# A change to a kernel

A Trainium2 kernel in raw Bass. Each change is traced through the code before it is run; then its result is given, and at the end why.

## The inputs

From the reference program:

~~~python
D_MODEL = 1024
BATCH = 1
SEQ = 256
DEPTH = 1
N_FOX_HEADS = 8
FOX_HEAD_DIM = 64
FOX_WIDTH = N_FOX_HEADS * FOX_HEAD_DIM
N_DIFF_HEADS = 4
DIFF_QK_DIM = 64
DIFF_V_DIM = 2 * DIFF_QK_DIM
DIFF_QK_WIDTH = N_DIFF_HEADS * 2 * DIFF_QK_DIM
DIFF_WIDTH = N_DIFF_HEADS * DIFF_V_DIM
MIX_WIDTH = FOX_WIDTH + DIFF_WIDTH
IN_SIZES = (FOX_WIDTH, FOX_WIDTH, FOX_WIDTH, N_FOX_HEADS,
            DIFF_QK_WIDTH, DIFF_QK_WIDTH, DIFF_WIDTH)
IN_WIDTH = sum(IN_SIZES)
IN_SPLITS = tuple(int(v) for v in np.cumsum(IN_SIZES)[:-1])
ROPE_THETA = 500000.0
ROPE_DIM = DIFF_QK_DIM // 4
D_FF = 2816
FFN_RESIDUAL_WEIGHT = 0.5
Q_BLOCK = 128
RMS_EPS = 1e-6
HG_HEADS = 8
HG_DK = 128
HG_DV = 128
HG_WIDTH = HG_HEADS * HG_DK
HG_CHUNK = 64
AT_HEADS = 8
AT_DH = 128
AT_WIDTH = AT_HEADS * AT_DH
MOBA_BLOCK = 256
MOBA_TOPK = 3
Q_CHUNK = 16
REL_BUCKETS = 32
REL_MAX_DIST = 128
D_FF_2 = -(-8 * D_MODEL // (3 * 256)) * 256
N_BRANCH = 2
NORM_EPS = 1e-6
IN_COLS = sum(IN_SIZES_2)
def setup_inputs(seed=0):
    out = dict(first_inputs(seed))
    for name, value in second_inputs(seed + 1).items():
        if name != "x":
            out[name + "_2"] = value
    return out
def setup_inputs(seed=0):
    import zlib
    import numpy as np
    out = dict(_drawn_inputs(seed))
    spreads = {}
    factors = {'ffn1_post_g': 3.858,
     'mix_post_g': 3.547,
     'fox_forget_b': 8.0,
     'diff_lambda_q1': 8.0,
     'diff_subln_g': 4.626,
     'ffn2_pre_g': 5.476,
     'ffn2_post_g': 7.928,
     'attn_norm_g_2': 5.625,
     'hg_out_norm_g_2': 8.0,
     'q_norm_g_2': 8.0,
     'k_norm_g_2': 8.0,
     'rel_bias_table_2': 5.003,
     'ffn_norm_g_2': 5.363}
    for name, (base, spread) in spreads.items():
        noise = np.random.default_rng([zlib.crc32(name.encode()), seed]).standard_normal(out[name].shape)
        drawn = base * np.exp(spread * noise) if base else spread * noise
        out[name] = __import__('jax').numpy.asarray(drawn.astype(out[name].dtype))
    for name, factor in factors.items():
        out[name] = (out[name] * factor).astype(out[name].dtype)
    return out
~~~

## The kernel

This version passes the check below. Parts that the changes do not touch are left out, as marked.

~~~python
from contextlib import ExitStack
import numpy as np
import concourse.bass as bass
from concourse import mybir
F32 = mybir.dt.float32
F32R = mybir.dt.float32r
BF16 = mybir.dt.bfloat16
U8 = mybir.dt.uint8
ALU = mybir.AluOpType
ACT = mybir.ActivationFunctionType
AX = mybir.AxisListType.X
P = 128
S = 256
TT = S // P
D = 1024
KT = D // P
# ... lines 17 to 19 left out
BLK = 512
# ... lines 21 to 25 left out
REL_BUCKETS, REL_MAX_DIST = 32, 128
# ... lines 27 to 48 left out
T_FFN1, T_WIN, T_WOUT, T_FFN2, T_WIN2, T_WHG, T_WAT, T_WOUT2, T_FFN3 = range(9)
TURN_AFTER = {T_WOUT: N_WOUT, T_WOUT2: N_WAT}
BY_TILE, BY_HALF = [(0, 0), (0, 1), (1, 0), (1, 1)], [(0, 0), (1, 0), (0, 1), (1, 1)]
DIFF_ONLY = [(0, 1), (1, 1)]
FILLS = [DIFF_ONLY if u == T_WOUT else BY_HALF if u in (T_FFN1, T_WOUT2) else BY_TILE for u in range(9)]
C_ID, C_TRI, C_ONES, C_MASK, C_COS, C_SIN, C_SAME = 0, 128, 256, 384, 512, 528, 544
C_END = 608
# ... lines 56 to 71 left out
G_TURN, G_QG, G_KG, G_GAM, G_END = 0, 72, 73, 74, 90
def constants():
# ... lines 74 to 85 left out
    lv = np.zeros((P, N_RADIX, QN), np.float32)
    for r, m in enumerate(RADIX):
        for i, (at, n) in enumerate(((QX, 3 * m), (QY, 2 * m), (QZ, m))):
            of_block = (np.arange(n * HALF // (4 * m)) // n)[None, :]
            lv[:, r, at:at + of_block.size] = (row % HALF // (4 * m) == of_block) & (row // m % 4 == i)
    dist = 255 - np.arange(S)
    exact = REL_BUCKETS // 2
    nf = np.maximum(dist, 1).astype(np.float32)
    large = exact + (np.log(nf / exact) / np.log(REL_MAX_DIST / exact) * (REL_BUCKETS - exact)).astype(np.int32)
    bucket = np.where(dist < exact, dist, np.minimum(large, REL_BUCKETS - 1))
    hot = (np.arange(REL_BUCKETS)[:, None] == bucket[None, :]).astype(np.float32)
    return c, lv, hot
# ... lines 98 to 104 stand in the diff
            return ctx.enter_context(nc.sbuf_tensor(name, shape, dt))
        def sem(name):
            return ctx.enter_context(nc.semaphore(name))
        level = sb("level", [P, N_RADIX, QN], U8)
# ... lines 109 to 111 left out
        x = sb("x", [P, TT, D])
# ... lines 113 to 115 left out
        act_in = sb("act_in", [P, KT, 2, S], F32R)
        act_hi, act_lo = act_in[:, :, 0, :], act_in[:, :, 1, :]
        xs = sb("xs", [P, TT, D])
        tmp = sb("tmp", [P, 2, BLK])
        junk = sb("junk", [P, D], BF16)
# ... lines 121 to 123 left out
        proj = sb("proj", [P, TT, PROJ])
# ... lines 125 to 135 left out
        idn, cols, rest = fixed[:, 0:P], fixed[:, P:P + G_END], fixed[:, P + G_END:P + G_END + C_END - P]
# ... lines 137 to 139 left out
        hot, rel = bias_parts[:, 0:S], bias_parts[:, S:S + 8]
# ... lines 141 to 155 left out
        acc = ctx.enter_context(nc.psum_tensor("acc", [P, TT, 2, BLK], F32))
        gu = ctx.enter_context(nc.psum_tensor("gu", [P, TT, BLK], F32))
        tp = ctx.enter_context(nc.psum_tensor("tp", [P, 2, BLK], F32))
        def block_banks(g):
            b = g - 6
            if b < 6:
                return [gu, acc[:, 0, :, :], acc[:, 1, :, :], acc[:, 0, :, :], tp, acc[:, 0, :, :]][g] if b < 0 else \
                    [gu, acc[:, 0, :, :], acc[:, 1, :, :]][b % 3]
            return [gu, tp][b % 2] if b < 14 else [acc[:, 0, :, :], tp][b % 2]
        def evac_n(g):
            return g + 1 - (4 if g > 7 else 0)
        def head_banks(n):
            return [acc[:, 1, :, :], gu, acc[:, 0, :, :], acc[:, 1, :, :], gu, acc[:, 0, :, :], acc[:, 1, :, :], tp][n]
        def head_places(tile, at, i):
            return tile[:, :, at + i * P:at + (i + 1) * P]
        FORMER = {3: 1, 5: 3, 14: 12, 15: 13, 16: 14, 17: 15, 18: 16, 19: 17, 21: 19, 22: 20, 23: 21}
        def right_of(ap, m):
# ... lines 173 to 181 stand in the diff
        hi_ready, lo_ready, piece_used = sem("hi_ready"), sem("lo_ready"), sem("piece_used")
        row_product, row_copied, row_padded = sem("row_product"), sem("row_copied"), sem("row_padded")
        row_out, rows_spread, bias_in, post_in = sem("row_out"), sem("rows_spread"), sem("bias_in"), sem("post_in")
        dve_setup, act_setup = sem("dve_setup"), sem("act_setup")
        src_ready, turn_full, turn_scaled = sem("src_ready"), sem("turn_full"), sem("turn_scaled")
        act_hi_ready, act_lo_ready = sem("act_hi_ready"), sem("act_lo_ready")
        row_sums, head_squares, head_sums = sem("row_sums"), sem("head_squares"), sem("head_sums")
# ... lines 189 to 299 left out
        decay_rows = xs[0:8, 1, 0:S]
        decay_rest = [xs[0:8, 1, (n + 1) * S:(n + 2) * S] for n in range(2)]
        decay_words = xs[0:8, 0, 0:3 * P]
        decay_parts = heads(decay_words.bitcast(BF16), 3)
        aug_words = [heads(proj[:, t, FOX_AUG:FOX_AUG + 4 * P], 4) for t in range(TT)]
        aug_q, aug_k = (heads(proj[:, t, FOX_AUG:FOX_AUG + 4 * P].bitcast(BF16), 4) for t in range(TT))
        def fill_bank(u, i):
            if u == T_WOUT:
                return gu[:, i, :]
# ... lines 309 to 324 stand in the diff
            return [a[:, 4 * h:4 * h + 4, t * P:(t + 1) * P] for a in (act_hi, act_lo)]
        X_TURNS = [T_FFN1, T_WIN, T_FFN2, T_WIN2, T_FFN3]
        def last_hT(h, t):
            return h[:, 2 * t:2 * t + 2, P:2 * P]
        gate, row = tmp[:, 0, :].rearrange("p (a n) -> p a n", a=2), tmp[:, 1, 0:S]
        turned_rstd, turned_hid = acc[:, 1, 0, 0:S], acc[:, 1, 1, :].rearrange("p (a n) -> p a n", a=2)
        head_sums_at, head_row = k_sb, q_sb[:, 0, :]
# ... lines 332 to 338 stand in the diff
            return [place[:, a, :] for place in turned_place(u, t, j)]
        POST = 58
        norms = []
        for name in ("pre0", "post0", "pre1", "diff", "post1", "pre2", "post2", "pre3", "moba_q", "moba_k", "hg",
# ... lines 343 to 347 left out
            else:
                norms += [(name, t, 10 + 8 * t, 8, 1 / 128) if name == "hg" else
                          (name, t, t + (POST if name[:4] == "post" else 0), 1, 1 / D) for t in range(TT)]
# ... lines 351 to 364 left out
        def await_bank(engine, m, t, b):
# ... lines 366 to 368 left out
            else:
                engine.wait_ge(piece_used, ACC_AFTER[m] - 1 + b)
# ... lines 371 to 391 left out
        def _(sp):
            def load(k, r, parts):
                if k in (N_FFN2, N_FFN2 + 1):
                    sp.wait_ge(pv_done, 4)
                    sp.wait_ge(hi_ready, k - RING + 1)
                elif k >= RING:
                    sp.wait_ge(lo_ready, k - RING + 1 + 3 * r)
                for dst, src in parts:
                    sp.dma_start(dst, src).then_inc(raw_in[k % RING], 16)
            def gate_up(f, k, r, c, j):
                dst = raw_place(k).rearrange("p (k n) -> p k n", k=4)
                load(k, r, [(dst[:, :, w * FC:(w + 1) * FC],
                             m.rearrange("(k p) n -> p k n", p=P)[:, 4 * j:4 * j + 4, bass.ds(c * FC, FC)])
                            for w, m in enumerate((wg_d[f], wu_d[f]))])
            def gate_or_up(w, k, r, c):
                dst = raw[:, k % RING, :].rearrange("p (k n) -> p k n", k=KT)
                load(k, r, [(dst[:, 4 * a:4 * a + 4, :],
                             w.rearrange("(k p) n -> p k n", p=P)[:, 4 * a:4 * a + 4, bass.ds(c * FC, FC)])
                            for a in range(2)])
# ... lines 411 to 419 stand in the diff
                    sp.dma_start(dst[:, 2 * a:2 * a + 2, w * FC:(w + 1) * FC],
# ... lines 421 to 434 stand in the diff
                else:
                    for j in range(2):
# ... lines 437 to 442 stand in the diff
                with sp.Fori(2, NC - 1) as c:
                    gate_or_up(wg_d[f], n0 + 5, c - 2, c)
                    down(f, n0 + 6, c - 2, c - 1)
                    gate_or_up(wu_d[f], n0 + 7, c - 2, c)
# ... lines 447 to 463 left out
            def post_gain(m):
                if m:
                    sp.wait_ge(x_half, 2 * TT * m)
                else:
                    sp.wait_ge(dve_setup, 1)
                sp.dma_start(post[:, :], post_d[m:m + 1, :].to_broadcast([P, D])).then_inc(post_in, 16)
# ... lines 470 to 490 left out
            for t in range(TT):
                for b in range(2):
                    for c in range(2 if t and b else 1):
                        sp.wait_ge(x_half, bank_n(4, t, b) + c)
                        at = slice(b * BLK + c * S, b * BLK + (c + 1) * S) if t and b else slice(b * BLK, (b + 1) * BLK)
                        sp.dma_start(out_d[t * P:(t + 1) * P, at], x[:, t, at]).then_inc(out_in, 16)
            sp.wait_ge(out_in, 16 * (2 * TT + 1))
        @block.tensor
        def _(pe):
# ... lines 500 to 505 left out
            def half(k, r, banks, j, t, u=None, tiles=range(4), first_j=0, after_first=None):
                if t == 0 and tiles[0] == 0:
                    pe.wait_ge(lo_ready, k + 1 + 3 * r)
# ... lines 509 to 514 left out
                if t and tiles[-1] == 3:
                    mm.then_inc(piece_used, 1)
# ... lines 517 to 520 left out
            def block_half(n0, g0, h, tiles=range(4)):
# ... lines 522 to 530 left out
                half(n0 + h // 2, 0, block_banks(g), h // 2 % 2, h % 2, tiles=tiles)
# ... lines 532 to 534 left out
            def turn_by_rows(banks, a, src):
                for n in range(2):
                    at = slice(64 * n, 64 * n + 64)
                    mm = pe.transpose(banks[:, n, 64 * a:64 * a + 64], src[at, :], idn[at, at])
                return mm
# ... lines 540 to 546 stand in the diff
                mm.then_inc(turn_full, 1)
            def fills(u, src, *which):
                for i in which:
                    fill(u, i, src)
            def filled(u, n):
                pe.wait_ge(act_lo_ready, turn_n(u) + n)
            def from_x(t, k):
                return x[:, t, k * P:(k + 1) * P]
            def turn_x_half(u, i):
                pe.wait_ge(x_half, 4 * (X_TURNS.index(u) - 1) + i + 1)
                fill(u, i, from_x)
            def warm_up(n):
                for _ in range(n):
# ... lines 560 to 578 stand in the diff
                    pe.matmul(gu[:, t, :], hi, w_hi, start=j == 0 and a == 0, stop=False)
                    pe.matmul(gu[:, t, :], lo, w_hi, start=False, stop=False)
                    if rests is not None:
# ... lines 582 to 624 stand in the diff
                filled(u, 2)
                half(n0 + 1, 0, banks, 1, 0, tiles=[0])
                if u == T_FFN3:
                    half(n0 + 1, 0, banks, 1, 0, tiles=[1, 2], after_first=lambda: turn_x_half(u, 2))
                else:
                    turn_x_half(u, 2)
                    half(n0 + 1, 0, banks, 1, 0, tiles=[1, 2])
                turn_x_half(u, 3)
                mm = half(n0 + 1, 0, banks, 1, 0, tiles=[3])
                if u in (T_FFN2, T_FFN3):
                    mm.then_inc(gu_first, 1)
                filled(u, 3)
# ... lines 637 to 641 left out
            def ffn(f, n0, u_next):
# ... lines 643 to 659 left out
                def features(k, r, banks):
                    pe.wait_ge(lo_ready if k != n0 + 2 else hi_ready, k + 1 + 3 * r)
# ... lines 662 to 666 left out
                    if k == n0 + 2:
                        pe.wait_ge(lo_ready, k + 1)
                    for a in range(2):
# ... lines 670 to 672 left out
                        mm.then_inc(piece_used if a else block_full, 1)
                def down(k, r, hT, first, t, ends=False):
                    if t == 0:
                        pe.wait_ge(lo_ready, k + 1 + 3 * r)
# ... lines 677 to 682 left out
                    if t:
                        mm.then_inc(piece_used, 1)
                def last_down(k, t):
                    if t == 0:
                        pe.wait_ge(lo_ready, k + 1)
                    w_hi, w_lo = (w.rearrange("p (k n) -> p k n", k=2) for w in split_weights(k))
                    for b in range(2):
                        if t and b and u_next is None:
                            for c in range(2):
# ... lines 692 to 695 left out
                                mm.then_inc(piece_used if c else last_part, 1)
                            return
                        for a in range(2):
                            mm = three(acc[:, t, b, :], *of_last(a, t), w_hi[:, a, b * BLK:(b + 1) * BLK],
                                       w_lo[:, a, b * BLK:(b + 1) * BLK], start=False, stop=a == 1)
                            if a:
                                mm.then_inc(piece_used if t and b else acc_bank, 1)
# ... lines 703 to 727 left out
                half(k + 1, 0, tp, 1, 0).then_inc(gu_first, 1)
# ... lines 729 to 748 left out
            def scores(p):
# ... lines 750 to 760 left out
                if p == 5:
                    pe.wait_ge(turn_scaled, scaled_n(turn_n(T_WOUT) + 1))
# ... lines 763 to 915 left out
            def two_heads(n):
# ... lines 917 to 924 left out
                pe.wait_ge(lo_ready, k + 1)
# ... lines 926 to 930 left out
                for a in range(2):
# ... lines 932 to 934 left out
                    mm.then_inc(piece_used if a else head_full, 1)
# ... lines 936 to 1020 left out
            pe.matmul(tp[:, 1, P:S], f[1], tri, start=False, stop=True).then_inc(decay_sum, 1)
# ... lines 1022 to 1030 left out
            half(N_WOUT + 2, 0, wout_banks(0), 0, 0, tiles=[3], first_j=1).then_inc(acc_bank, 1)
# ... lines 1032 to 1108 left out
            for b in range(2):
                half(N_WOUT2 + 2 + b, 0, acc[:, :, b, :], 1, 0, T_WOUT2).then_inc(acc_bank, 1)
# ... lines 1111 to 1119 left out
        def _(act):
            def hi(k, r=0):
                act.wait_ge(raw_in[k % RING], landed(k, r))
                if isinstance(r, int) and k >= RING and k not in EXTRA:
                    act.wait_ge(piece_used, slot_former(k) + 1 + 3 * r)
                elif k >= RING and k not in EXTRA:
                    act.wait_ge(piece_used, k - RING + 1 + 3 * r)
                act.activation(split_weights(k)[0], raw_place(k), ACT.Copy).then_inc(hi_ready, 1)
            def fills(u, *which):
                if u in TURN_AFTER:
                    act.wait_ge(piece_used, TURN_AFTER[u])
                for i in which:
                    f = turn_n(u) + i
                    act.wait_ge(turn_scaled, scaled_n(f))
                    act.activation(turned_place(u, *FILLS[u][i])[0], heads(tmp[:, f % 2, :], 4), ACT.Copy)\
                       .then_inc(act_hi_ready, 1)
            def x_sums(m, t):
# ... lines 1137 to 1144 stand in the diff
            def acc_sums(m, t, b):
                await_bank(act, m, t, b)
                act.wait_ge(row_sums, row_n(f"post{m}", t, b) - 1)
                at = POST + 2 * t + b
# ... lines 1149 to 1169 left out
            def ffn(f, n0, n1):
                h0, s0, t0 = 2 * f * NC, 2 * f * (NC - 2), f * (2 * NC - 1)
                def edge_silu(k, c, t):
                    if t == 0:
                        act.wait_ge(gu_first, 2 * f + (2 if c else 1))
                    else:
                        act.wait_ge(piece_used, k + 1)
                    if f or c:
                        act.wait_ge(h_ready, h0 + 2 * c - 1 + t)
                    act.activation(sil[:, t, :], (tp if c else gu)[:, t, 0:FC], ACT.Silu, scale=rstd[:, t:t + 1])                       .then_inc(sil_ready, 1)
                def silu(c, a):
                    act.wait_ge(gate_scaled, s0 + 2 * c - 1 + a)
                    act.wait_ge(h_ready, h0 + 2 * c - 1 + a)
                    act.activation(sil[:, a, :], gate[:, a, :], ACT.Silu).then_inc(sil_ready, 1)
                def hidden(c, a):
                    act.wait_ge(h_ready, h0 + 2 * c + 1 + a)
                    act.activation(hT_hi[:, a, :], hid[:, a, :], ACT.Copy).then_inc(hT_hi_ready, 1)
# ... lines 1187 to 1197 left out
                act.activation(row, turned_rstd, ACT.Copy).then_inc(rstd_row, 1)
                act.wait_ge(hT_full, 3 * f + 1)
                act.activation(hT_hi[:, :, :], turned_hid, ACT.Copy).then_inc(hT_hi_ready, 1)
# ... lines 1201 to 1204 left out
                act.wait_ge(piece_used, n0 + 5)
# ... lines 1206 to 1222 left out
                for t in range(TT):
# ... lines 1224 to 1226 left out
                    act.activation(last_hT(act_hi, t), heads(gu[:, t, 0:S], 2), ACT.Copy).then_inc(hT_hi_ready, 1)
            def evac(g, used, dst):
                act.wait_ge(piece_used, used)
# ... lines 1230 to 1243 left out
            def q_out(p):
                kind, i = pair(p)
                act.wait_ge(qkT_full, p + 1)
                if kind == 1:
                    act.activation(q_sb[:, 0, :], turned[:, 0, 0:S], ACT.Copy, scale=FOX_SCALE).then_inc(qT_ready, 1)
                elif kind == 0:
                    act.activation(fox_q[:, i, :], turned[:, 0, 0:S], ACT.Copy, scale=FOX_SCALE).then_inc(qT_ready, 1)
                else:
                    act.activation(q_sb[:, :, :], heads(turned[:, 0, :], 2), ACT.Copy,
                                   scale=cols[:, G_QG:G_QG + 1]).then_inc(qT_ready, 1)
# ... lines 1254 to 1276 left out
            def fox_hi(p):
                act.wait_ge(o_out, p + 1)
                act.activation(heads(act_hi[:, p - 4, :], 2), fox_scaled(p), ACT.Copy).then_inc(fox_hi_ready, 1)
            def weights_out(p):
# ... lines 1281 to 1285 left out
                act.activation(to[:, 0, 0:n], turned[:, 0, 0:n], ACT.Copy).then_inc(pT_a, 1)
            def diff_and_fox():
                def first_out(p):
# ... lines 1289 to 1291 left out
                    act.activation(proj[:, 0, MIX + BLK + p * P:MIX + BLK + (p + 1) * P], o_place(p, 0, 0), ACT.Copy,
                                   scale=rden[:, n + 2:n + 3]).then_inc(o_first, 1)
# ... lines 1294 to 1347 left out
            def rounded_out(p):
                act.wait_ge(pv_done, p + 1)
                act.activation(attn_hi(p - 8), heads(gu[:, 0, :], 2), ACT.Copy).then_inc(attn_hi_ready, 1)
# ... lines 1351 to 1376 left out
            def load_table(n, function):
                act.activation(warm[:, n:n + 1], mhalf[:, 0:1], function)
            def first_hi(j, a, n):
                cut = slice(a * BLK, (a + n) * BLK)
# ... lines 1381 to 1397 stand in the diff
                act.dma_start(row_d, proj[0:8, 0, 0:TOEP]).then_inc(row_out, 16)
                act.wait_ge(tail_in, 16 * 3)
                act.activation(fgw_split[:, :, 0, :], fgw[:, :, :], ACT.Copy).then_inc(act_setup, 1)
            act.dma_start(fixed[:, 0:G_END + P], fixed_d[:, 0:G_END + P]).then_inc(head_in, 16)
# ... lines 1402 to 1424 stand in the diff
                          row_d.rearrange("(o h) n -> o h n", o=1).to_broadcast([P, 8, TOEP])).then_inc(rows_spread, 16)
            norms_between(0, T_WIN, N_WIN)
            act.wait_ge(rstd_ready, norm_n("pre1", 0))
            for h in range(4):
# ... lines 1429 to 1434 left out
            act.activation(lf[:, 3, :, :], lf[:, 2, :, :], ACT.Exp, scale=-1.0).then_inc(gate_log, 1)
# ... lines 1436 to 1452 left out
            act.activation(head_row, tp[:, 0, 0:S], ACT.Copy).then_inc(rstd_row, 1)
            for n in range(HG_PIECES):
                hi(N_WIN2 + 7 + n)
                if n < 4:
                    for i in (2 * n, 2 * n + 1):
# ... lines 1458 to 1460 left out
                        act.activation(head_places(proj, HF, i), z, ACT.Sigmoid, scale=-1.0).then_inc(hg_sig, 1)
            h = HG_FIRST + HG_LEAD
            def along(h):
                after(N_WIN2, 6, h)
                if h in MOBA_Q_SQUARES:
# ... lines 1466 to 1471 left out
                    act.activation(xs[:, t, :], proj[:, t, AQ:AQ + D], ACT.Square).then_inc(head_squares, 1)
# ... lines 1473 to 1520 left out
            for t in range(TT):
                act.wait_ge(head_sums, head_n("moba_q", t))
                act.activation(xs[:, t, :], proj[:, t, AK:AK + D], ACT.Square).then_inc(head_squares, 1)
# ... lines 1524 to 1530 left out
            for t in range(TT):
                after(N_WIN2, 6, h + 3 + t)
                act.activation(proj[:, t, HF:HF + D], proj[:, t, HG:HG + D], ACT.Sigmoid).then_inc(hg_gate, 1)
# ... lines 1534 to 1544 left out
            for t in range(TT):
                act.activation(proj[:, t, G0:G0 + 2 * D], proj[:, t, G0:G0 + 2 * D], ACT.Sigmoid).then_inc(merge_gates, 1)
# ... lines 1547 to 1561 left out
        def _(pool):
# ... lines 1563 to 1587 left out
            def ffn(f):
                h0, s0 = 2 * f * NC, 2 * f * (NC - 2)
                pool.wait_ge(rstd_row, rstd_rows(f))
                with pool.Fori(1, NC - 1) as c:
                    for a in range(2):
                        pool.wait_ge(gate_sum, s0 + 2 * c - 1 + a)
                        pool.tensor_tensor(gate[:, a, :], gate[:, a, :], row, ALU.mult).then_inc(gate_scaled, 1)
# ... lines 1595 to 1680 left out
        def _(dve):
# ... lines 1682 to 1686 left out
            def lo(k, r=0):
                dve.wait_ge(hi_ready, k + 1 + 3 * r)
                w_hi, w_lo = split_weights(k)
                dve.tensor_tensor(w_lo, raw_place(k), w_hi.bitcast(F32), ALU.subtract).then_inc(lo_ready, 1)
            def half_lo(k, b):
                dve.wait_ge(hi_ready, k + 1)
# ... lines 1693 to 1695 left out
                if b:
                    ins.then_inc(lo_ready, 1)
            def tiles_lo(k, a, n):
                dve.wait_ge(hi_ready, k + 1)
# ... lines 1700 to 1702 left out
                if a + n == 4:
                    ins.then_inc(lo_ready, 1)
            def fill_scaled(u, i):
                f = turn_n(u) + i
                dve.wait_ge(turn_full, f + 1)
                if f >= 2:
                    dve.wait_ge(act_lo_ready, f - 1)
                at = G_TURN + 8 * u + 4 * FILLS[u][i][1]
                dve.tensor_tensor(heads(tmp[:, f % 2, :], 4), heads(fill_bank(u, i), 4),
                                  per(cols[:, at:at + 4], P), ALU.mult).then_inc(turn_scaled, 1)
            def fill_rest(u, i):
                f = turn_n(u) + i
                dve.wait_ge(act_hi_ready, f + 1)
                hi, rest = turned_place(u, *FILLS[u][i])
                dve.tensor_tensor(rest, heads(tmp[:, f % 2, :], 4), hi.bitcast(F32), ALU.subtract)\
                   .then_inc(act_lo_ready, 1)
            def fills(u, *which):
                for first in which[::2]:
                    for i in (first, first + 1):
                        fill_scaled(u, i)
                    for i in (first, first + 1):
                        fill_rest(u, i)
# ... lines 1725 to 1749 left out
            def residual(j, t, b):
                await_bank(dve, j, t, b)
                dve.tensor_tensor(columns(x, t, b), columns(x, t, b), acc[:, t, b, :], ALU.add).then_inc(x_half, 1)
# ... lines 1753 to 1785 left out
            def ffn(f, n0, n1):
                h0, s0, t0 = 2 * f * NC, 2 * f * (NC - 2), f * (2 * NC - 1)
                def product(c, t):
                    dve.wait_ge(sil_ready, h0 + 2 * c + t + 1)
                    if f and not c:
                        dve.wait_ge(hT_full, 3 * f)
                    if c:
                        dve.wait_ge(hT_lo_ready, t0 + 2 * c - 1)
                    dve.scalar_tensor_tensor(out=hid[:, t, :], in0=(tp if c else gu)[:, t, FC:2 * FC], scalar=rstd[:, t:t + 1],
                                             in1=sil[:, t, :], op0=ALU.mult, op1=ALU.mult).then_inc(h_ready, 1)
                def gate_parts(k, r, c, a):
                    if a:
                        dve.wait_ge(piece_used, k + 1 + 3 * r)
                    else:
                        dve.wait_ge(block_full, s0 + 2 * c - 1)
                    dve.tensor_reduce(gate[:, a, :], tp[:, a, :].rearrange("p (two n) -> p n two", two=2), AX, ALU.add)                       .then_inc(gate_sum, 1)
                def up_parts(k, r, c, a):
                    if a:
                        dve.wait_ge(piece_used, k + 1 + 3 * r)
                    else:
                        dve.wait_ge(block_full, s0 + 2 * c)
                    dve.tensor_reduce(hid[:, a, :], gu[:, a, :].rearrange("p (two n) -> p n two", two=2), AX, ALU.add)                       .then_inc(up_sum, 1)
# ... lines 1808 to 1810 left out
                def hidden(c, a):
                    dve.wait_ge(hT_hi_ready, t0 + 2 * c + a)
                    dve.tensor_tensor(hT_lo[:, a, :], hid[:, a, :], hT_hi[:, a, :].bitcast(F32), ALU.subtract).then_inc(hT_lo_ready, 1)
# ... lines 1814 to 1820 left out
                dve.tensor_tensor(hT_lo[:, :, :], turned_hid, hT_hi[:, :, :].bitcast(F32), ALU.subtract)                   .then_inc(hT_lo_ready, 1)
# ... lines 1822 to 1845 left out
                for t in range(TT):
                    dve.wait_ge(hT_hi_ready, t0 + 2 * NC - 2 + t)
                    dve.tensor_tensor(last_hT(act_lo, t), heads(gu[:, t, 0:S], 2), last_hT(act_hi, t).bitcast(F32),
                                      ALU.subtract).then_inc(hT_lo_ready, 1)
            def evac(g, used, dst):
                dve.wait_ge(piece_used, used)
# ... lines 1852 to 1945 left out
            def fox_lo(p):
                dve.wait_ge(fox_hi_ready, p - 3)
                dve.tensor_tensor(heads(act_lo[:, p - 4, :], 2), fox_scaled(p), heads(act_hi[:, p - 4, :].bitcast(F32), 2),
                                  ALU.subtract).then_inc(fox_lo_ready, 1)
# ... lines 1950 to 2075 left out
            def first_lo(j, a, n):
                cut = slice(a * BLK, (a + n) * BLK)
                if a + n == 4:
                    dve.wait_ge(hi_ready, j + 1)
                else:
                    dve.wait_ge(part_hi, a + 1 if j == 0 else 4)
# ... lines 2082 to 2097 stand in the diff
                dve.tensor_copy(id16[:, :], idn)
                dve.tensor_copy(mask16[:, :], mask)
                dve.tensor_copy(level[:, :, :].rearrange("p l n -> p (l n)"), post[:, 0:N_RADIX * QN])
                dve.wait_ge(act_setup, 1)
                dve.tensor_tensor(fgw_split[:, :, 1, :], fgw[:, :, :], fgw_split[:, :, 0, :].bitcast(F32), ALU.subtract)\
                   .then_inc(dve_setup, 1)
                g = cols[:, G_TURN + 8 * T_WOUT + 4:G_TURN + 8 * T_WOUT + 8]
                link(dve.tensor_scalar(g, g, 1.0 - LAM_INIT, None, ALU.mult))
# ... lines 2106 to 2126 stand in the diff
            dve.wait_ge(rstd_ready, norm_n("pre1", 1))
            dve.wait_ge(row_out, 16)
            for h in range(4):
                after(N_WIN, 0, h)
            dve.wait_ge(gate_rows, 1)
            dve.tensor_copy(tmp[0:16, 1, 0:S], tp[0:16, 0, 0:S]).then_inc(gate_copied, 1)
            g0, g1 = cols[:, G_GAM:G_GAM + 8], cols[:, G_GAM + 8:G_GAM + 16]
            link(dve.tensor_tensor(lb[:, 0, :], g0, g1, ALU.max))
            dve.tensor_tensor(lb[:, 1, :], g0, lb[:, 0, :], ALU.subtract)
            dve.tensor_tensor(lb[:, 2, :], g1, lb[:, 0, :], ALU.subtract).then_inc(lb_in, 1)
# ... lines 2137 to 2161 left out
            dve.scalar_tensor_tensor(out=lf[:, 0, :, :], in0=lf[:, 1, :, :], scalar=0.0, in1=lf[:, 4, :, :],
                                     op0=ALU.min, op1=ALU.subtract).then_inc(log_f_ready, 1)
            for h in range(4, 11):
                after(N_WIN, 0, h)
                if h == 9:
                    dve.wait_ge(decay_sum, 1)
                    dve.tensor_copy(decay_rows, tp[0:8, 1, 0:S]).then_inc(aug_ready, 1)
# ... lines 2169 to 2179 left out
            def summed(i):
                n, a = i // 2, i % 2
                if a:
                    dve.wait_ge(piece_used, N_WIN2 + 5 + n)
# ... lines 2184 to 2240 left out
            def decay_keys(r, t):
# ... lines 2242 to 2250 left out
                dve.tensor_tensor(k[:, :, 2, :], k[:, :, 2, :], f[:, :, 3:4].to_broadcast([P, D // (4 * m), m]), ALU.mult)                   .then_inc(hg_k, 1)
# ... lines 2252 to 2280 left out
            def square_sums(name, t):
                dve.wait_ge(head_squares, head_n(name, t) - head_n("diff", 3))
                at = {"moba_q": 26, "moba_k": 42, "hg": 10}[name] + 8 * t
                dve.tensor_reduce(sums[:, at:at + 8], heads(xs[:, t, :], 8), AX, ALU.add).then_inc(head_sums, 1)
# ... lines 2285 to 2288 left out
            for t in range(TT):
                dve.wait_ge(hg_q0, 8)
                dve.wait_ge(hg_f, 8)
                dve.tensor_tensor(decayed(t), proj[:, t, HQ:HQ + D], xs[:, t, :], ALU.mult).then_inc(hg_q, 1)
# ... lines 2293 to 2351 left out
            def merge_hg(b):
                dve.wait_ge(piece_used, N_WHG + 2 + 2 * b)
                dve.wait_ge(merge_gates, TT)
                for t in range(TT):
                    total, gate = (proj[:, t, col + b * BLK:col + (b + 1) * BLK] for col in (HI, G0))
                    dve.tensor_tensor(total, acc[:, t, b, :], gate, ALU.mult).then_inc(merged, 1)
            def merge_at(b):
                dve.wait_ge(piece_used, N_WAT + 2 + 2 * b)
                s = slice(b * BLK, (b + 1) * BLK)
                gate, total = proj[:, :, G1:G1 + D][:, :, s], proj[:, :, HI:HI + D][:, :, s]
                link(dve.tensor_tensor(gate, (gu, tp)[b][:, :, :], gate, ALU.mult))
                dve.wait_ge(merged, TT * (b + 1))
                dve.tensor_tensor(total, total, gate, ALU.add).then_inc(src_ready, 1)
# ... lines 2365 to 2383 left out
            dve.wait_ge(piece_used, N_END - 1)
# ... lines 2385 to 2388 left out
            dve.tensor_tensor(last[:, 0:S], last[:, 0:S], gu[:, 0, 0:S], ALU.add).then_inc(x_half, 1)
            dve.wait_ge(piece_used, N_END)
            dve.tensor_tensor(last[:, S:BLK], last[:, S:BLK], gu[:, 1, 0:S], ALU.add).then_inc(x_half, 1)
def kernel(**inputs):
    import concourse.bacc as bacc
    from concourse.bass_utils import run_bass_kernel_spmd
    def of(name, *shape):
        return np.ascontiguousarray(np.asarray(inputs[name]).reshape(shape))
    const, lv, hot_np = constants()
    one = np.ones((P, 8), np.float32)
    def by_feature(name):
        return of(name, KT, P).T
    def of_head(name, times):
        return np.repeat(of(name, P, 1), times, axis=1)
    packed_cols = np.concatenate([
        by_feature("ffn1_pre_g"), by_feature("mix_pre_g"),
        one[:, 0:4], of_head("diff_subln_g", 4),
        by_feature("ffn2_pre_g"), by_feature("attn_norm_g_2"), of_head("hg_out_norm_g_2", 8), one, one,
        by_feature("ffn_norm_g_2"), of("q_norm_g_2", P, 1), of("k_norm_g_2", P, 1),
        of("hg_lb_gamma_2", 2, KT, P).transpose(2, 0, 1).reshape(P, 16)], axis=1)
# ... lines 2409 to 2415 stand in the diff
        for what, name in zip(("gate", "up"), names):
            arrays[f"{what}{f}"] = of(name, D, D_FF)
        arrays[f"down{f}"] = of(names[2], D_FF, D)
    arrays["w_in"] = of("w_in", D, 3080)
    arrays["w_out"] = of("w_out", D, D)
    arrays["w_in_2"] = of("w_in_2", D, PROJ)
    for name in ("w_branch_hg_2", "w_branch_attn_2", "w_out_2"):
        arrays[name] = of(name, D, D)
    arrays["fixed"] = np.concatenate([const[:, 0:P], packed_cols, const[:, P:]], axis=1)
    arrays["packed_rows"] = np.ascontiguousarray(packed_rows)
    arrays["post_gains"] = np.concatenate([of(n, 1, D) for n in ("ffn1_post_g", "mix_post_g", "ffn2_post_g")], axis=0)
    arrays["bias_parts"] = np.concatenate([hot_np, of("rel_bias_table_2", REL_BUCKETS, 8)], axis=1)
    arrays["level_masks"] = lv.reshape(P, -1)
    nc = bacc.Bacc("TRN2", target_bir_lowering=False, num_devices=1)
    d = {n: nc.dram_tensor("in_" + n, a.shape, mybir.dt.from_np(a.dtype), kind="ExternalInput").ap() for n, a in arrays.items()}
# ... lines 2431 to 2437 stand in the diff
    r = run_bass_kernel_spmd(nc, [{"in_" + n: a for n, a in arrays.items()}], core_ids=[0])
    return r.results[0]["out"].reshape(1, S, D)
~~~

## The check

Each version is built for the chip and then run in the instruction-level simulator with its race detector on. The run must end, and the outputs must be finite and agree with the reference within bounds. A version can fail by a data race, a semaphore race, a deadlock, NaN or inf, wrong values, a read of memory that it has not written, or a refusal by the build. The simulator fills memory that was never written with NaN and refuses most reads of bytes that still belong to an earlier tile.

## Change 1, to the kernel above

~~~diff
--- before.py
+++ after.py
@@ -98,7 +98,7 @@
 def per(ap, m):
     n = ap.shape[1]
     return ap.rearrange("p (k o) -> p k o", o=1).to_broadcast([ap.shape[0], n, m])
-def build(nc, x_d, wg_d, wu_d, wd_d, win_d, wout_d, win2_d, whg_d, wat_d, wout2_d,
+def build(nc, x_d, x_turned_d, wg_d, wu_d, wd_d, win_d, wout_d, win2_d, whg_d, wat_d, wout2_d,
           fixed_d, rows_d, post_d, bias_parts_d, level_d, out_d, row_d, skew_d):
     with ExitStack() as ctx:
         def sb(name, shape, dt=F32):
@@ -173,9 +173,10 @@
             return ap.rearrange("p (b two m) -> p b two m", two=2, m=m)[:, :, 1, :]
         def heads(ap, n):
             return ap.rearrange("p (h n) -> p h n", h=n)
-        x_in = [sem(f"x_in{i}") for i in range(2 * TT)]
+        x_in = [sem(f"x_in{t}") for t in range(TT)]
+        turned_in = [sem(f"turned_in{i}") for i in range(KT // 2)]
         part_in = [sem(f"part_in{i}") for i in range(4)]
-        tile_turned, tile_hi, tile_lo = sem("tile_turned"), sem("tile_hi"), sem("tile_lo")
+        tile_hi, tile_lo = sem("tile_hi"), sem("tile_lo")
         part_hi, part_lo, warm_ready, fixed_in = sem("part_hi"), sem("part_lo"), sem("warm_ready"), sem("fixed_in")
         head_in, bias_parts_in, tail_in = sem("head_in"), sem("bias_parts_in"), sem("tail_in")
         raw_in = [sem(f"raw_in{s}") for s in range(RING)]
@@ -309,16 +310,12 @@
             return {T_FFN2: acc[:, 1, :, :], T_WHG: acc[:, 1, :, :], T_WOUT2: gu}.get(u, tp)[:, i % 2, :]
         def rows_joined(banks):
             return banks.rearrange("p two (a m) -> p a two m", m=64)
-        def first_bank(i, a):
-            return tp[:, a, 0:P] if i and a < 2 else acc[:, (a - 2 * i) // 2, a % 2, 0:P]
-        def first_place(i, a):
-            t, h = FILLS[T_FFN1][i]
-            return [x[:, 4 * h + a, t * P:(t + 1) * P] for x in (act_hi, act_lo)]
-        def first_gain(i, a):
-            at = G_TURN + 4 * FILLS[T_FFN1][i][1] + a
+        x_turned = xs[:, :, :].rearrange("p t d -> p (t d)").rearrange("p (k n) -> p k n", k=KT)
+        def first_gain(k):
+            at = G_TURN + 8 * T_FFN1 + k
             return cols[:, at:at + 1]
         def scaled_n(f):
-            return f - 1
+            return f + 1
         def turned_place(u, t, h):
             if u in (T_WHG, T_WOUT2):
                 return [heads(proj_rounded[:, t, col + h * BLK:col + (h + 1) * BLK], 4) for col in (HF, HG)]
@@ -332,7 +329,7 @@
         def rstd_rows(f):
             return f + 1 if f < 2 else f + 2
         def turn_n(u):
-            return 4 * u - (4 if u > T_WAT else 0) - (2 if u > T_WOUT else 0)
+            return 4 * (u - 1) - (4 if u > T_WAT else 0) - (2 if u > T_WOUT else 0)
         def stationary(u, t, j, a):
             if u == T_WAT:
                 return [place(2 * j + a // 2)[:, a % 2, t * P:(t + 1) * P] for place in (attn_hi, attn_lo)]
@@ -411,9 +408,10 @@
             def down(f, k, r, c):
                 dst = raw[:, k % RING, :].rearrange("p (k n) -> p k n", k=2)
                 load(k, r, [(dst[:, w, :], wd_d[f][bass.ds(c * FC + w * P, P), :]) for w in range(2)])
-            def x_part(t, h):
-                sp.dma_start(x[:, t, h * BLK:(h + 1) * BLK], x_d[t * P:(t + 1) * P, h * BLK:(h + 1) * BLK])\
-                  .then_inc(x_in[2 * t + h], 16)
+            def x_tile(t):
+                sp.dma_start(x[:, t, :], x_d[t * P:(t + 1) * P, :]).then_inc(x_in[t], 16)
+            def turned_part(i):
+                sp.dma_start(x_turned[:, 2 * i:2 * i + 2, :], x_turned_d[:, 2 * i:2 * i + 2, :]).then_inc(turned_in[i], 16)
             def half_piece(j, a):
                 dst = raw[:, j, :].rearrange("p (k n) -> p k n", k=4)
                 for w, m in enumerate((wg_d[0], wu_d[0])):
@@ -421,14 +419,10 @@
                                  m.rearrange("(k p) n -> p k n", p=P)[:, 4 * j + 2 * a:4 * j + 2 * a + 2, 0:FC])\
                       .then_inc(part_in[2 * j + a], 16)
             def first_pieces():
-                x_part(0, 0)
-                half_piece(0, 0)
-                x_part(1, 0)
-                half_piece(0, 1)
-                x_part(0, 1)
-                half_piece(1, 0)
-                x_part(1, 1)
-                half_piece(1, 1)
+                for j in range(2):
+                    for a in range(2):
+                        turned_part(2 * j + a)
+                        half_piece(j, a)
             def ffn(f, n0):
                 if f == 0:
                     first_pieces()
@@ -437,6 +431,8 @@
                         gate_up(f, n0 + j, 0, 0, j)
                 gate_or_up(wg_d[f], n0 + 2, 0, 1)
                 if f == 0:
+                    for t in range(TT):
+                        x_tile(t)
                     sp.dma_start(fixed[:, G_END + P:], fixed_d[:, G_END + P:]).then_inc(fixed_in, 16)
                 gate_or_up(wu_d[f], n0 + 3, 0, 1)
                 down(f, n0 + 4, 0, 0)
@@ -540,7 +536,7 @@
             def fill(u, i, src):
                 t, h = FILLS[u][i]
                 f = turn_n(u) + i
-                if f >= 4:
+                if f >= 2:
                     pe.wait_ge(turn_scaled, scaled_n(f - 2))
                 for a in range(4):
                     mm = pe.transpose(fill_bank(u, i)[:, a * P:(a + 1) * P], src(t, 4 * h + a), idn)
@@ -560,19 +556,6 @@
                     pe.matmul(gu[:, 1, :], junk[:, 0:P], junk[:, 0:BLK], start=True, stop=True)
             def first_block():
                 u = T_FFN1
-                def turn(i):
-                    t, h = FILLS[u][i]
-                    pe.wait_ge(x_in[2 * t + h], 16)
-                    if i >= 2:
-                        fill(u, i, from_x)
-                        return
-                    for a in range(4):
-                        if i and a == 2:
-                            pe.wait_ge(tile_lo, 2)
-                        mm = pe.transpose(first_bank(i, a), from_x(t, 4 * h + a), idn)
-                        if a < 3:
-                            mm.then_inc(tile_turned, 1)
-                    mm.then_inc(turn_full, 1)
                 def product(j, t, a, rests=None):
                     w_hi, w_lo = (w.rearrange("p (k n) -> p k n", k=4)[:, a, :] for w in split_weights(j))
                     hi, lo = (place[:, a, :] for place in turned_place(u, t, j))
@@ -582,43 +565,32 @@
                         pe.wait_ge(*rests)
                     return pe.matmul(gu[:, t, :], hi, w_lo, start=False, stop=j == 1 and a == 3)
                 pe.wait_ge(warm_ready, 1)
-                warm_up(7)
-                pe.wait_ge(head_in, 16)
-                turn(0)
-                warm_up(3)
+                warm_up(9)
                 pe.wait_ge(bias_parts_in, 16)
-                pe.matmul(gu[0:8, 1, 0:S], rel, hot, start=True, stop=True).then_inc(row_product, 1)
+                pe.matmul(tp[0:8, 0, 0:S], rel, hot, start=True, stop=True).then_inc(row_product, 1)
+                warm_up(2)
+                for a in range(4):
+                    pe.wait_ge(tile_lo, 1 + a)
+                    if a < 3:
+                        pe.wait_ge(part_hi, 1 + a)
+                        product(0, 0, a, rests=(part_lo, 1 + a))
+                    else:
+                        pe.wait_ge(hi_ready, 1)
+                        product(0, 0, a, rests=(lo_ready, 1))
+                    mm = product(0, 1, a)
+                mm.then_inc(piece_used, 1)
+                pe.wait_ge(part_hi, 4)
                 for a in range(2):
-                    pe.wait_ge(tile_lo, 1 + a)
-                    pe.wait_ge(part_hi, 1 + a)
-                    product(0, 0, a, rests=(part_lo, 1 + a))
-                    if a == 0:
-                        turn(1)
-                pe.wait_ge(row_copied, 1)
-                for a in range(2):
-                    pe.wait_ge(tile_lo, 3 + a)
-                    product(0, 1, a)
-                turn(2)
-                filled(u, 1)
-                pe.wait_ge(part_hi, 3)
-                product(0, 0, 2, rests=(part_lo, 3))
-                pe.wait_ge(hi_ready, 1)
-                product(0, 0, 3, rests=(lo_ready, 1))
-                filled(u, 2)
-                product(0, 1, 2)
-                turn(3)
-                product(0, 1, 3).then_inc(piece_used, 1)
-                filled(u, 3)
-                pe.wait_ge(part_hi, 4)
-                product(1, 0, 0, rests=(part_lo, 4))
-                product(1, 0, 1)
+                    pe.wait_ge(tile_lo, 5 + a)
+                    product(1, 0, a, rests=None if a else (part_lo, 4))
+                    product(1, 1, a)
                 pe.wait_ge(hi_ready, 2)
+                pe.wait_ge(tile_lo, 8)
                 product(1, 0, 2, rests=(lo_ready, 2))
                 product(1, 0, 3).then_inc(gu_first, 1)
-                filled(u, 4)
-                for a in range(4):
-                    mm = product(1, 1, a)
-                mm.then_inc(piece_used, 1)
+                pe.wait_ge(row_copied, 1)
+                product(1, 1, 2)
+                product(1, 1, 3).then_inc(piece_used, 1)
             def start_block(u, n0, banks):
                 filled(u, 1)
                 half(n0, 0, banks, 0, 0)
@@ -1137,8 +1109,7 @@
                 if m:
                     act.wait_ge(x_half, bank_n(m - 1, t, 1))
                 else:
-                    act.wait_ge(x_in[2 * t], 16)
-                    act.wait_ge(x_in[2 * t + 1], 16)
+                    act.wait_ge(x_in[t], 16)
                 if m or t:
                     act.wait_ge(row_sums, row_n(f"pre{m}", t) - 1)
                 act.activation(junk[:, :], x[:, t, :], ACT.Square, accum_out=sums[:, t:t + 1]).then_inc(row_sums, 1)
@@ -1381,17 +1352,13 @@
                 act.wait_ge(part_in[2 * j + a // 2], 32)
                 act.activation(split_weights(j)[0][:, cut], raw[:, j, cut], ACT.Copy)\
                    .then_inc(hi_ready if a + n == 4 else part_hi, 1)
-            def first_turned(i, *tiles):
-                for a in tiles:
-                    if a == 3:
-                        act.wait_ge(turn_full, i + 1)
-                    else:
-                        act.wait_ge(tile_turned, 3 * i + a + 1)
-                    ins = act.activation(first_place(i, a)[0], first_bank(i, a), ACT.Copy, scale=first_gain(i, a))
-                    ins.then_inc(act_hi_ready if a == 3 else tile_hi, 1)
+            def first_turned(*tiles):
+                for k in tiles:
+                    act.wait_ge(turned_in[k // 2], 16)
+                    act.activation(act_hi[:, k, :], x_turned[:, k, :], ACT.Copy, scale=first_gain(k)).then_inc(tile_hi, 1)
             def row_from_bank():
                 act.wait_ge(row_product, 1)
-                act.activation(proj[0:8, 0, 0:S], gu[0:8, 1, 0:S], ACT.Copy).then_inc(row_copied, 1)
+                act.activation(proj[0:8, 0, 0:S], tp[0:8, 0, 0:S], ACT.Copy).then_inc(row_copied, 1)
             def first_setup():
                 act.wait_ge(row_copied, 1)
                 act.wait_ge(row_padded, 1)
@@ -1402,23 +1369,19 @@
             act.dma_start(bias_parts[:, :], bias_parts_d).then_inc(bias_parts_in, 16)
             act.wait_ge(pool_step, 1)
             load_table(0, ACT.Silu)
-            first_turned(0, 0)
-            first_hi(0, 0, 1)
-            first_turned(0, 1)
-            first_hi(0, 1, 1)
-            first_turned(0, 2)
-            row_from_bank()
-            first_turned(1, 0, 1)
-            first_turned(0, 3)
-            first_turned(1, 2, 3)
-            first_hi(0, 2, 1)
-            first_hi(0, 3, 1)
+            act.wait_ge(head_in, 16)
+            for a in range(4):
+                first_turned(a)
+                first_hi(0, a, 1)
+                if a == 1:
+                    row_from_bank()
+            first_turned(4, 5)
             first_hi(1, 0, 2)
-            fills(T_FFN1, 2)
+            first_turned(6, 7)
+            first_hi(1, 2, 2)
+            hi(2)
+            act.wait_ge(piece_used, 1)
             x_sums(0, 0)
-            first_hi(1, 2, 2)
-            fills(T_FFN1, 3)
-            hi(2)
             ffn(0, N_FFN1, N_WIN)
             act.wait_ge(row_out, 16)
             act.dma_start(skew_d.rearrange("(p h n) -> p h n", p=P, h=8),
@@ -2082,16 +2045,12 @@
                 w_hi, w_lo = split_weights(j)
                 dve.tensor_tensor(w_lo[:, cut], raw[:, j, cut], w_hi[:, cut].bitcast(F32), ALU.subtract)\
                    .then_inc(lo_ready if a + n == 4 else part_lo, 1)
-            def first_rest(i, *tiles):
-                for a in tiles:
-                    if a == 3:
-                        dve.wait_ge(act_hi_ready, i + 1)
-                    else:
-                        dve.wait_ge(tile_hi, 3 * i + a + 1)
-                    hi, rest = first_place(i, a)
-                    ins = dve.scalar_tensor_tensor(out=rest, in0=first_bank(i, a), scalar=first_gain(i, a),
-                                                   in1=hi.bitcast(F32), op0=ALU.mult, op1=ALU.subtract)
-                    ins.then_inc(act_lo_ready if a == 3 else tile_lo, 1)
+            def first_rest(*tiles):
+                for k in tiles:
+                    dve.wait_ge(tile_hi, k + 1)
+                    dve.scalar_tensor_tensor(out=act_lo[:, k, :], in0=x_turned[:, k, :], scalar=first_gain(k),
+                                             in1=act_hi[:, k, :].bitcast(F32), op0=ALU.mult, op1=ALU.subtract)\
+                       .then_inc(tile_lo, 1)
             def first_setup():
                 dve.wait_ge(tail_in, 16 * 3)
                 dve.wait_ge(fixed_in, 16)
@@ -2106,21 +2065,14 @@
             dve.memset(junk[:, 0:BLK], 0.0).then_inc(warm_ready, 1)
             dve.memset(lf[:, 5:9, :, :], 0.0)
             dve.memset(proj[0:8, 0, S:TOEP], MASKED).then_inc(row_padded, 1)
-            first_rest(0, 0)
-            first_lo(0, 0, 1)
-            first_rest(0, 1)
-            first_lo(0, 1, 1)
-            first_rest(1, 0, 1)
-            first_rest(0, 2, 3)
-            first_rest(1, 2, 3)
-            first_lo(0, 2, 1)
-            first_lo(0, 3, 1)
-            fill_scaled(T_FFN1, 2)
+            dve.wait_ge(head_in, 16)
+            for a in range(4):
+                first_rest(a)
+                first_lo(0, a, 1)
+            first_rest(4, 5)
             first_lo(1, 0, 2)
-            fill_rest(T_FFN1, 2)
-            fill_scaled(T_FFN1, 3)
+            first_rest(6, 7)
             first_lo(1, 2, 2)
-            fill_rest(T_FFN1, 3)
             lo(2)
             ffn(0, N_FFN1, N_WIN)
             norms_between(0, T_WIN, N_WIN)
@@ -2409,7 +2361,7 @@
     packed_rows = np.concatenate([
         of(n, 1, 64) for n in ("diff_lambda_q1", "diff_lambda_k1", "diff_lambda_q2", "diff_lambda_k2")
     ] + [of("fox_forget_b", 1, 8)], axis=1)
-    arrays = {"x": of("x", S, D)}
+    arrays = {"x": of("x", S, D), "x_turned": np.ascontiguousarray(of("x", S, KT, P).transpose(2, 1, 0))}
     for f, names in enumerate((("ffn1_w_gate", "ffn1_w_up", "ffn1_w_down"),
                                ("ffn2_w_gate", "ffn2_w_up", "ffn2_w_down"),
                                ("w_ffn_gate_2", "w_ffn_up_2", "w_ffn_down_2"))):
@@ -2431,7 +2383,7 @@
     out = nc.dram_tensor("out", (S, D), F32, kind="ExternalOutput").ap()
     skew = nc.dram_tensor("skew", (P * 8 * TOEP,), F32, kind="Internal").ap()
     row = nc.dram_tensor("bias_rows", (8, TOEP), F32, kind="Internal").ap()
-    build(nc, d["x"], [d[f"gate{f}"] for f in range(3)], [d[f"up{f}"] for f in range(3)],
+    build(nc, d["x"], d["x_turned"], [d[f"gate{f}"] for f in range(3)], [d[f"up{f}"] for f in range(3)],
           [d[f"down{f}"] for f in range(3)], d["w_in"], d["w_out"], d["w_in_2"], d["w_branch_hg_2"],
           d["w_branch_attn_2"], d["w_out_2"], d["fixed"], d["packed_rows"], d["post_gains"], d["bias_parts"],
           d["level_masks"], out, row, skew)
~~~

### Trace

1. Hunks in order.
- `build` gains `x_turned_d`.
- `x_in` shrinks from four semaphores to two; `turned_in` (4) is new; `tile_turned` goes.
- `first_bank` and `first_place` go; `x_turned` is a view of `xs` as [P, 8, 256]; `first_gain(k)`; `scaled_n` becomes `f + 1`.
- `turn_n` loses 4.
- SP: `x_tile`, `turned_part`, a new order in `first_pieces`; x loads come after piece 2.
- PE: the `fill` threshold changes from 4 to 2; `first_block` is rewritten; the row product moves from `gu` to `tp`.
- ACT: `x_sums` waits, `first_turned`, `row_from_bank`, new order.
- DVE: `first_rest` and its order.
- Host: array `x_turned`, argument passing.

2. Host layout. `of("x", S, KT, P).transpose(2, 1, 0)` gives [P, KT, S], element (p, k, s) = x[s, k*128+p]. `x_turned` is xs viewed [P, 2048] then [P, 8, 256]. `act_hi[:, k, :]` is [P, 256], with stride 512 from one k to the next. The sizes match and feature k*128+p lands on partition p. `first_gain(k)` is column G_TURN + 8*0 + k, and `by_feature("ffn1_pre_g")` is `of(name, KT, P).T`, [P, 8]. This closes. The DMA slice `x_turned_d[:, 2i:2i+2, :]` has 512 contiguous elements per partition.

3. Is `xs` used by something else early? `decay_rows` and the head squares come in later phases, ordered after ffn work by long chains. Initial DVE memsets touch `junk`, `lf`, `proj`. The post-norm of branch 0 may write xs, but it follows the down projections, which need `piece_used` values beyond the first block, and DVE's own reads of x_turned precede them. ACT's reads precede `tile_hi` 8, which DVE awaits. This closes on the printed lines.

4. turn_n counts. Previously turn_n(T_FFN1)=0, T_WIN=4, T_WOUT=8, T_FFN2=12-2=10. Now T_WIN=0, T_WOUT=4, T_FFN2=6, T_WIN2=10, T_WHG=14, T_WOUT2=28-4-4-2=18, T_FFN3=22. All later turns drop by 4, consistent with no T_FFN1 fills. Does each counter lose exactly four increments? `turn_full`: formerly one per i for four i; now none. `act_hi_ready`: formerly a==3 of two parts plus two fills = 4; now none. `act_lo_ready`: likewise 4. `turn_scaled`: formerly fills 2 and 3 only, 2; hence f-1 meant count at f=2 is 1. Now f=0 is count 1, `f + 1`. All agree.

5. Thresholds. `fill`: f>=2 waits `turn_scaled >= f-1`, meaning fill f-2 scaled. f=0,1 wait for nothing on that line. The bank for T_WIN is `tp[:, i % 2, :]`. Before, f=4 waited on f=2 scaled (the tp bank's former user). Now tp's previous users are ffn gate products of FFN1, and the fill of T_WIN first waits on `x_half` (`turn_x_half`, or similar), which follows the acc sums of tile 0, hence tile 0's products of every down piece. The tp readers are DVE gate_parts and ACT/DVE edge products; the DVE raises `x_half` after its own of these and after its `sil_ready` waits for the ACT's. This closes.
`fill_scaled` writes tmp[f%2]; `f >= 2` waits `act_lo_ready >= f-1`. At f=0 and 1, tmp bank 0 is `gate`, bank 1 holds `row`. Formerly f=4 waited act_lo_ready>=3, which T_FFN1 had met long ago; it was not protecting gate/row either. `gate`'s last reader is ACT silu, feeding the downs; `row`'s is Pool, the same chain. ACT `fills`: `turn_scaled >= scaled_n(f)`, f+1, matches. Parity: turn_n shifted by 4, even, so tmp slots keep.

6. Other raw constants for these counters. `scores`: `pe.wait_ge(turn_scaled, scaled_n(turn_n(T_WOUT) + 1))` is symbolic. `filled` uses turn_n. Left-out lines may use literals; printed ones do not. `x_half` uses X_TURNS.index(u)-1, unchanged with T_FFN1 at index 0.

7. SP raw_in. x no longer uses x_in[2,3]; `x_sums` waits x_in[t], 16: one DMA each. `turned_in[i]` one DMA, 16. `part_in` still two DMAs, 32. Another reader of x is `postnorm` after x_sums? postnorm(0,...) on DVE reads x; formerly it could rely on the DVE having seen turned tiles. Now x_sums(0,t) gives rstd, and pre-norm waits put DVE after `row_sums` for t=0 and 1; product uses `rstd`. That rstd depends on ACT row_sums after x_in[t]. Does anything enforce DVE seeing x_in[1]? rstd for tile 1 needs sums from x_sums(0,1), in the left-out part of ffn, and scaling needs it. This closes on that reliance.

8. PE first block. `warm_up(9)` writes gu[:,1] from junk with start=True. Then the `tp[0:8,0,0:S]` row product after bias_parts_in. Then warm_up(2) on gu[:,1]. Product: `gu[:, t, :]` with hi, start at j==0 and a==0. t=0 bank gu[:,0], t=1 bank gu[:,1]; start clears each. Good; warm-ups precede in queue order.
Is gu, with (FC gate, FC up) = 512 columns, read early? Only after gu_first / piece_used.

9. Waits in the a loop: `tile_lo >= 1+a`. DVE order: first_rest(0), first_lo(0,0,1), first_rest(1), ... part_hi from ACT: first_hi(0,0),(0,1),(0,2) give 1,2,3; (0,3) gives hi_ready 1; first_hi(1,0,2) gives part_hi 4; first_hi(1,2,2) hi_ready 2. DVE first_lo(0,a,1): condition `a + n == 4` → hi_ready 1; otherwise part_hi a+1. Good: first_lo(0,0..2) part_lo 1,2,3; (0,3) lo_ready 1; first_lo(1,0,2) part_lo 4; (1,2,2) lo_ready 2. The PE's waits match: rests part_lo 1+a, lo_ready 1, part_lo 4, lo_ready 2. For j=1 a=1, tile_lo 6 waited; hi of tile is implied since lo follows hi through tile_hi. For a=2: tile_lo 8. Product(1,1,0) uses w_lo already ready.

10. turned_place(u, t, j) for T_FFN1 gives the [4j:4j+4, t*P] slices of act_hi/act_lo, [P,4,128]; place[:, a, :] is tile 4j+a. Correct.

11. Semaphore races on `piece_used`: increments after product(0,1,3) and product(1,1,3), 1 then 2, both PE. ACT's added `act.wait_ge(piece_used, 1)` before x_sums(0,0): x_sums writes `junk`, which PE warm-ups read. Warm-ups precede piece 1 on the in-order PE, so the WAR closes. Formerly a transitive chain covered it.
`hi(2)` moved before it: writes the split place of piece 2; k=2 < RING or not is unseen; its waits unchanged. `raw_in[2]` only.

12. row bank. The ACT reads tp[0:8,0,0:S] into proj, then row_copied. ACT order: first_turned(1), first_hi(0,1), row_from_bank needs row_product, which needs bias_parts_in and warm_ready only. No cycle: DVE does warm_ready before awaiting head_in. Next tp writer: the PE after first_block, `pe.wait_ge(row_copied, 1)` stands before product(1,1,2), so later tp writes follow. row_from_bank writes proj[0:8,0,0:S]; DVE memset touches S:TOEP, disjoint.

13. gu_first: incremented at product(1,0,3); ACT edge_silu t=0 reads gu[:,0,0:FC], bank gu[:,0], while PE continues in gu[:,1]: other bank. Closed. Edge_silu t=1 waits piece_used k+1 = 2 with k=1.

14. Ordering of head_in: ACT waits 16 on its own DMA to `fixed[:, 0:G_END+P]`, holding idn and cols. DVE now waits head_in itself before using gains. PE no longer waits head_in; its next uses of idn (turn fills, rstd) come after ACT/DVE outputs that followed head_in, so it is transitively ordered. x read by PE transposes follows x_half. `act.wait_ge(pool_step, 1)` is unchanged; `from_x` is still used by turn_x_half.

15. Does ACT see landing of x_turned before DVE reads? DVE reads `x_turned[:, k]` after tile_hi k+1, posted by ACT after turned_in. Multiple ACT increments to tile_hi are one-engine, in order. The DVE scalar gain is fp32 [P,1], legal; three operands all SBUF from partition 0. act_hi as F32R bitcast F32 as before.

16. SP deadlock? first_pieces have no waits; then load(n0+2), x tiles, fixed. DVE first_setup awaits fixed_in as before. ACT hi(2) waits raw_in[2], issued before x. No cycle: x_sums needs piece_used 1, which needs turned parts and pieces 0 only. ffn's ACT and DVE continuations need piece_used 2, which needs row_copied, posted earlier by ACT. DVE's lo(2) waits hi_ready 3, posted by ACT before its piece_used wait.

17. Rounded values: scale*x on ACT in fp32 rounded to F32R and DVE's exact subtraction repeat the previous arithmetic. x is now unnormalised and gain-applied as before, rstd applied later.

18. The weighing. All counters shift consistently, and no printed line reads an earlier number. The riskiest new access is x_sums writing `junk` against the PE warm-ups, closed by `act.wait_ge(piece_used, 1)`; next the tp row bank, closed by `pe.wait_ge(row_copied, 1)`. Residual risk sits in left-out lines that read x or use counts. The forecast is a pass.

Verdict before the run: it passes the check (chance of passing: 80 in 100).

### Result

The version passed the check. It also gave the right result on a Trainium2 chip.

## Why change 1 passed

A near version failed with a data race:

~~~text
RaceCondition: Single-core race (core 0)
WRITE(junk) without proper synchronization with prior op READ(junk) which is PE instruction #12, but this WRITE is only synchronized with PE instructions through #10.
Prior Instruction I-528 :  PE Matmult out=[dt.float32@gu_set+512:[[1024, 128], [1, 512]]] in=[dt.bfloat16@junk_set:[[1024, 128], [1, 512]], dt.bfloat16@junk_set:[[1024, 128], [1, 128]]] start_tensor_calc=True stop_tensor_calc=True tile_size=(128, 128) tile_position=(0, 0) 
[cut]
~~~

From that version to this one:

~~~diff
--- before.py
+++ after.py
@@ -1381,4 +1381,5 @@
             first_hi(1, 2, 2)
             hi(2)
+            act.wait_ge(piece_used, 1)
             x_sums(0, 0)
             ffn(0, N_FFN1, N_WIN)
~~~

The easiest place to break was `x_sums(0, 0)`. It writes all of `junk` through `act.activation(junk[:, :], ...)`, while the PE warm-ups read `junk[:, 0:P]` and `junk[:, 0:BLK]` for `gu[:, 1, :]`. The change moves the ACT off the PE's output: `first_turned` now waits only for `turned_in`, and `hi(2)` for its own load.

The last PE event the ACT has then seen is `row_product`, in `row_from_bank`. The PE issues `warm_up(9)`, the row product and `warm_up(2)`, so the row product is matmul 10 and the last warm-up is 12. The message says exactly this: the write is ordered with the PE "through #10" and the unprotected read is "#12", output at `gu_set+512`.

The line `act.wait_ge(piece_used, 1)` keeps it right. `piece_used` first rises at `mm.then_inc(piece_used, 1)` after `product(0, 1, 3)`, which follows every warm-up; the Trainium skill states that matmuls start and complete in program order.

In the kernel before the change, `first_turned(1, 0, 1)` waited for transposes issued after `warm_up(3)`, and `fills(T_FFN1, 2)` for later ones. Those waits went away with the transposes. The wait for `row_product` stayed and had also covered every warm-up, because the row product then came after `warm_up(3)`; now `warm_up(2)` follows it, so the dependence had to be restored by hand. The values of `turn_n` all drop by four together; `turn_scaled` loses only two increments, which the new `scaled_n` takes up.

The trace in hindsight. Step 11 decided it: it named the `junk` write against the warm-up reads and the wait that closes it, which is the pair in the message. A false statement is in step 16, which says `piece_used` 1 "needs turned parts and pieces 0 only". It also needs `warm_ready`, `bias_parts_in`, `head_in` and `pool_step`, which stand ahead of those products on the PE, ACT or DVE; the first three do not depend on the x loads, the post of `pool_step` is not printed, and the run ended, so there was no cycle. Steps 3, 5, 6, 7 and 13 rested partly on left-out lines: later users of `xs`, the T_WIN fills, literal counts, the second `x_sums` and the `edge_silu` calls. The pass settles these for the run made: no race, hang or wrong value came from them.

To carry over. To carry over: when a change replaces PE transposes with loads, list every buffer that the removed waits ordered by the way, such as a scratch tile read by warm-up matmuls, and for each later write of a buffer that the PE reads find what orders it after the last reading PE matmul or transpose, such as a wait, direct or through another engine, on an increment carried by that instruction or by a later one.
